# A change to a kernel

A Trainium2 kernel in Tile. Each change is traced through the code before it is run; then its result is given, and at the end why.

## The inputs

From the reference program:

~~~python
D_MODEL = 1024
BATCH = 1
SEQ = 2048
DEPTH = 1
D_MIX = D_MODEL
CONV_CH = D_MIX // 2
CONV_WIDTH = 31
FOX_HEADS = 8
FOX_HEAD_DIM = 64
FOX_WIDTH = FOX_HEADS * FOX_HEAD_DIM
Q_BLOCK = 128
N_MEM = 256
MEM_HEADS = 4
MEM_HEAD_DIM = 128
MEM_INNER = MEM_HEADS * MEM_HEAD_DIM
D_FF = 4 * D_MODEL
EPS = 1e-6
NEG_INF = -1e30
IN_COLS = 2 * CONV_CH + 3 * FOX_WIDTH + FOX_HEADS
kernel_name = "hymba_conformer_fox_sandwich_memory"
_drawn_inputs = setup_inputs
def setup_inputs(seed: int = 0) -> dict:
    key = jax.random.key(seed)
    ks = jax.random.split(key, 24)
    nrm = lambda k, shape, fan_in: jax.random.normal(k, shape, jnp.float32) * (fan_in ** -0.5)
    gain = lambda k, shape: 1.0 + 0.05 * jax.random.normal(k, shape, jnp.float32)
    small = lambda k, shape: 0.02 * jax.random.normal(k, shape, jnp.float32)
    L = DEPTH
    return {
        "x": jax.random.normal(ks[0], (BATCH, SEQ, D_MODEL), jnp.float32),
        "mem": jax.random.normal(ks[1], (BATCH, N_MEM, D_MODEL), jnp.float32),
        "norm_mix_pre": gain(ks[2], (L, D_MODEL)),
        "norm_mix_post": gain(ks[3], (L, D_MODEL)),
        "w_in": nrm(ks[4], (L, D_MODEL, IN_COLS), D_MODEL),
        "b_forget": jax.random.uniform(ks[5], (L, FOX_HEADS), jnp.float32, 1.0, 5.0),
        "conv_w": nrm(ks[6], (L, CONV_WIDTH, CONV_CH), CONV_WIDTH),
        "conv_b": small(ks[7], (L, CONV_CH)),
        "conv_ln_g": gain(ks[8], (L, CONV_CH)),
        "conv_ln_b": small(ks[9], (L, CONV_CH)),
        "w_out": nrm(ks[10], (L, D_MIX, D_MODEL), D_MIX),
        "norm_mem_pre": gain(ks[11], (L, D_MODEL)),
        "norm_mem_post": gain(ks[12], (L, D_MODEL)),
        "norm_memkv": gain(ks[13], (L, D_MODEL)),
        "w_mq": nrm(ks[14], (L, D_MODEL, MEM_INNER), D_MODEL),
        "w_mk": nrm(ks[15], (L, D_MODEL, MEM_INNER), D_MODEL),
        "w_mv": nrm(ks[16], (L, D_MODEL, MEM_INNER), D_MODEL),
        "w_mo": nrm(ks[17], (L, MEM_INNER, D_MODEL), MEM_INNER),
        "norm_mlp_pre": gain(ks[18], (L, D_MODEL)),
        "norm_mlp_post": gain(ks[19], (L, D_MODEL)),
        "w_up": nrm(ks[20], (L, D_MODEL, D_FF), D_MODEL),
        "w_down": nrm(ks[21], (L, D_FF, D_MODEL), D_FF),
    }
def setup_inputs(seed=0):
    import zlib
    import numpy as np
    out = dict(_drawn_inputs(seed))
    spreads = {}
    factors = {'conv_ln_b': 4.148}
    for name, (base, spread) in spreads.items():
        noise = np.random.default_rng([zlib.crc32(name.encode()), seed]).standard_normal(out[name].shape)
        drawn = base * np.exp(spread * noise) if base else spread * noise
        out[name] = __import__('jax').numpy.asarray(drawn.astype(out[name].dtype))
    for name, factor in factors.items():
        out[name] = (out[name] * factor).astype(out[name].dtype)
    return out
~~~

## The kernel

This version passes the check below. Parts that the changes do not touch are left out, as marked.

~~~python
from contextlib import ExitStack
import numpy as np
import concourse.bass as bass
import concourse.tile as tile
from concourse import mybir
from concourse._compat import with_exitstack
from concourse.masks import make_identity
F32 = mybir.dt.float32
F32R = mybir.dt.float32r
AF = mybir.ActivationFunctionType
ALU = mybir.AluOpType
AX = mybir.AxisListType
PSUM = bass.MemoryType.PSUM
DRAM = bass.MemoryType.DRAM
P = 128
S = 2048
D = 1024
KT = D // P
TC = 512
NCH = S // TC
HALF = 1024
NH = 8
DH = 64
CONV = 31
PAD = CONV - 1
CCH = 512
NMEM = 256
MH = 4
DFF = 4096
EPS = 1e-6
NEG = -1e30
QB = 256
BUFS = {
    "wr": 2, "wh": 2, "wl": 2, "xh": 1, "xl": 1,
    "mk": 6, "bk": 7, "vk": 1,
    "mu": 5, "bu": 2, "bp": 2,
    "ms": 4, "bs": 3, "vs": 3,
    "mm": 2, "sc": 2, "pt": 2, "o": 1, "stat": 1,
}
MAIN = dict(k="mk", u="mu", u2="mu", s="ms", ps="mm", tp="mm", pv="mm", w=("wh", "wl"))
SIDE = dict(k="bk", u="bu", u2="bp", s="bs", ps="sc", tp="pt", pv="o", w=("xh", "xl"))
class Trunk:
    def __init__(self, ctx, tc, ins, out):
        self.tc = tc
        self.nc = tc.nc
        self.i = ins
        self.out = out
        self.n = 0
        pool = lambda name, **kw: ctx.enter_context(tc.tile_pool(name=name, bufs=1, **kw))
        self.cpool = pool("const")
        self.sb = pool("sb")
        self.pp = pool("ps", space=PSUM)
        self.dr = pool("dr", space=DRAM)
    def _t(self, pool, shape, dt, tag, bufs, name):
        self.n += 1
        return pool.tile(shape, dt, name=f"{name}_{self.n}", tag=tag, bufs=bufs)
    def tile(self, tag, shape, dt=F32, name="t"):
        return self._t(self.sb, shape, dt, tag, BUFS[tag], name)
    def ps(self, tag, shape=(P, TC)):
        return self._t(self.pp, list(shape), F32, tag, BUFS[tag], tag)
    def st(self, shape, dt=F32, name="st"):
        return self._t(self.sb, shape, dt, "st", 16, name)
    def dram(self, shape, dt=F32, name="d"):
        self.n += 1
        return self.dr.tile(shape, dt, name=f"{name}_{self.n}", tag=f"{name}_{self.n}")
    def load(self, dst, src):
        self.nc.gpsimd.dma_start(dst, src)
    def store(self, dst, src):
        self.nc.sync.dma_start(dst, src)
    def add(self, out, a, b):
        self.nc.vector.tensor_tensor(out=out, in0=a, in1=b, op=ALU.add)
    def mul(self, out, a, b):
        self.nc.vector.tensor_tensor(out=out, in0=a, in1=b, op=ALU.mult)
    def split(self, hi, lo, x):
        self.nc.scalar.copy(hi, x)
        self.nc.vector.tensor_tensor(out=lo, in0=x, in1=hi.bitcast(F32), op=ALU.subtract)
    def scaled_split(self, hi, lo, x, s):
        self.nc.scalar.activation(hi, x, AF.Copy, scale=s)
        self.nc.vector.scalar_tensor_tensor(
            out=lo, in0=x, scalar=s, in1=hi.bitcast(F32), op0=ALU.mult, op1=ALU.subtract)
    def weight(self, src, shape, into=None, g=MAIN):
        raw = self.tile("wr", [P] + shape, F32, "wr")
        self.nc.sync.dma_start(raw, src)
        if into is None:
            hi, lo = [self.tile(t, [P] + shape, F32R, t) for t in g["w"]]
        else:
            hi, lo = into
        self.split(hi, lo, raw)
        return hi, lo
    def wtiles(self, src, g=MAIN):
        wh, wl = self.weight(src, [KT, P], g=g)
        return [(wh[:, k], wl[:, k]) for k in range(KT)]
    def mm3(self, ps, lhs, rhs, first=True, last=True):
        mm = self.nc.tensor.matmul
        n = len(lhs)
        for j, ((ah, al), (bh, bl)) in enumerate(zip(lhs, rhs)):
            mm(ps, ah, bh, start=first and j == 0, stop=False)
            mm(ps, ah, bl, start=False, stop=False)
            mm(ps, al, bh, start=False, stop=last and j == n - 1)
    def square_sum(self, ss, x, first, tag):
        if first:
            self.nc.scalar.activation(ss, x, AF.Square)
        else:
            sq = self.tile(tag, list(x.shape), name="sq")
            self.nc.scalar.activation(sq, x, AF.Square)
            self.add(ss, ss, sq)
    def token_mean(self, ss, ones, w=TC):
        ps = self.ps("stat")
        n = w // P
        for t in range(n):
            self.nc.tensor.matmul(ps[:, t : t + 1], ss[:, t * P : (t + 1) * P], ones[:, 0:1],
                                  start=True, stop=True)
        return ps[:, :n]
    def token_rstd(self, ss, ones, w=TC):
        m = self.token_mean(ss, ones, w)
        r = self.st([P, w // P], name="rstd")
        self.nc.scalar.activation(r, m, AF.Sqrt, bias=self.eps, scale=1.0)
        self.nc.vector.reciprocal(r, r)
        return r
    def spread(self, r, tag):
        n = r.shape[1]
        dg = self.tile(tag, [P, n, P], name="diag")
        self.mul(dg, self.ident.unsqueeze(1).to_broadcast([P, n, P]), r.unsqueeze(2).to_broadcast([P, n, P]))
        ps = self.ps("stat")
        self.nc.tensor.matmul(ps[:, : n * P], self.ones, dg.rearrange("p n q -> p (n q)"), start=True, stop=True)
        return ps[:, : n * P]
    @staticmethod
    def ktiles(hl):
        his, los = hl
        return [(his[k // 4][:, k % 4], los[k // 4][:, k % 4]) for k in range(KT)]
    def pair8(self, w, name, tags):
        ts = [self.tile(tag, [P, 4, w], F32R, name) for tag in tags]
        return ts[0::2], ts[1::2]
    def setup(self):
        nc, i = self.nc, self.i
        ct = lambda shape, name, dt=F32: self.cpool.tile(shape, dt, name=name)
        self.ident = ct([P, P], "ident")
        make_identity(nc, self.ident)
        self.ones = ct([P, P], "ones")
        nc.vector.memset(self.ones, 1.0)
        self.onesD = ct([P, 1], "onesD")
        nc.vector.memset(self.onesD, 1.0 / D)
        self.onesC = ct([P, P], "onesC")
        nc.vector.memset(self.onesC, 1.0 / CCH)
        self.eps = ct([P, 1], "eps")
        nc.vector.memset(self.eps, EPS)
        self.g = ct([P, 7, KT], "gains")
        self.cw = ct([P, 4, CONV], "convw")
        self.cvec = ct([P, 3, 4], "cvec")
        self.bf = ct([NH, 1], "bf")
        self.wf = ct([P, KT, 64], "wf", F32R)
        self.carry = ct([NH, 1], "carry")
        self.rs = {c: ct([P, NH, 4], f"rs{c}") for c in range(NCH)}
        self.d_u = [self.dram([P, PAD + S], name="du") for _ in range(4)]
        self.d_cu = [self.dram([P, 4, TC], name="dcu") for _ in range(NCH)]
        self.d_att = [[self.dram([P, TC], name="datt") for _ in range(NCH)] for _ in range(4)]
        self.d_k = [[self.dram([2, 2, DH, HALF], name="dk") for _ in range(2)] for _ in range(4)]
        self.d_q = [[self.dram([2, 2, DH, TC], name="dq") for _ in range(NCH)] for _ in range(4)]
        self.d_v = [self.dram([NH, P, 8, P], name="dv") for _ in range(2)]
        self.d_nc = [self.dram([NH, HALF], name="dnc") for _ in range(2)]
        self.d_rs = [self.dram([NH, TC], name="drs") for _ in range(NCH)]
        self.d_mk = self.dram([P, MH, 2, NMEM], name="dmk")
        self.d_mv = self.dram([P, 2, 2, MH * P], name="dmv")
        self.d_x1 = [self.dram([P, KT, TC], name="dx1") for _ in range(NCH)]
        self.d_x2 = [self.dram([P, KT, TC], name="dx2") for _ in range(NCH)]
    def setup_late(self):
        nc, i = self.nc, self.i
        self.load(self.cw, i["conv_w"])
        self.load(self.cvec, i["cvec"])
        self.load(self.bf, i["b_forget"])
        nc.vector.memset(self.wf.bitcast(F32), 0.0)
        raw = self.tile("vs", [P, KT, NH], name="wfraw")
        self.load(raw, i["w_f"])
        nc.scalar.copy(self.wf[:, :, 0:NH], raw)
        nc.vector.tensor_tensor(out=self.wf[:, :, 32 : 32 + NH], in0=raw,
                                in1=self.wf[:, :, 0:NH].bitcast(F32), op=ALU.subtract)
        z = self.st([P, PAD], name="zpad")
        nc.vector.memset(z, 0.0)
        for t in range(4):
            self.store(self.d_u[t][:, :PAD], z)
    def mem_load(self):
        m = [self.tile("bu", [P, 4, NMEM], name="mem") for _ in range(2)]
        for b in range(2):
            self.nc.sync.dma_start(m[b], self.i["mem"][4 * b : 4 * b + 4].rearrange("k p t -> p k t"))
        return m
    def x_load(self, c, dma, tag):
        xs = []
        for b in range(2):
            t = self.tile(tag, [P, 4, TC], name="x")
            dma(t, self.i["x"][4 * b : 4 * b + 4, :, c * TC : (c + 1) * TC].rearrange("k p t -> p k t"))
            xs.append(t)
        return xs
    def normed(self, out, xs, g, w, tags, stag="ms"):
        nc = self.nc
        ss = self.tile(stag, [P, w], name="nss")
        for k in range(KT):
            self.square_sum(ss, xs[k // 4][:, k % 4], k == 0, stag)
        yield 4
        r = self.spread(self.token_rstd(ss, self.onesD, w), stag)
        yield 1
        hl = self.pair8(w, "h", tags)
        for k in range(KT):
            x = xs[k // 4][:, k % 4]
            nc.vector.scalar_tensor_tensor(out=x, in0=x, scalar=g[:, k : k + 1], in1=r,
                                           op0=ALU.mult, op1=ALU.mult)
            if k % 2:
                sl = slice(k % 4 - 1, k % 4 + 1)
                self.split(hl[0][k // 4][:, sl], hl[1][k // 4][:, sl], xs[k // 4][:, sl])
                yield 2.4
        out.extend(self.ktiles(hl))
    def mem_stage(self, mt):
        nc, i = self.nc, self.i
        mk = self.tile("bk", [P, MH, 2, NMEM], F32R, name="mk")
# ... lines 214 to 220 left out
        mv = self.tile("bk", [P, 2, 2, MH * P], F32R, name="mv")
        pss = [self.ps("sc") for _ in range(2)]
# ... lines 223 to 232 left out
    def mix_in(self, h, ht, late=None):
# ... lines 234 to 239 left out
        for b in range(2):
            wv = []
            for q in range(2):
                wv.append([self.tile("mu", [P, 4, 256], F32R, name="wv") for _ in range(2)])
                self.weight(i["w_v"][b, q], [4, 256], wv[q])
            wk = [(wv[k // 4][0][:, k % 4], wv[k // 4][1][:, k % 4]) for k in range(KT)]
            for t in range(8):
# ... lines 247 to 249 left out
                v = self.tile("ms", [P, 4, 2, DH], F32R, name="v")
# ... lines 251 to 256 left out
    def glu(self, h, t, ht, late):
# ... lines 258 to 260 left out
        for j in range(2):
# ... lines 262 to 266 left out
            sig = self.tile("ms", [P, TC], name="sig")
# ... lines 268 to 284 left out
    def qk(self, h, t, ht):
        nc, i = self.nc, self.i
        for base in (12, 8):
            w = self.wtiles(i["w_in"][base + t])
            for j in range(2):
                ps = self.ps("mm")
                self.mm3(ps, w, ht[j])
                o = self.tile("mu", [P, 2, TC], F32R, name="qk")
# ... lines 293 to 298 left out
    def conv_push(self, c, t):
        nc = self.nc
        box = {}
        def begin():
            if t == 0:
                self.acc = self.tile("vk", [P, 4, TC], name="acc")
            box["u"] = u = self.tile("vs", [P, PAD + TC], name="cu")
            self.load(u, self.d_u[t][:, c * TC : (c + 1) * TC + PAD])
            nc.vector.tensor_scalar(
                out=self.acc[:, t], in0=u[:, 0:TC], scalar1=self.cw[:, t, 0:1],
                scalar2=self.cvec[:, 0, t : t + 1], op0=ALU.mult, op1=ALU.add)
        def tap(w):
            a = self.acc[:, t]
            nc.vector.scalar_tensor_tensor(
                out=a, in0=box["u"][:, w : w + TC], scalar=self.cw[:, t, w : w + 1], in1=a,
                op0=ALU.mult, op1=ALU.add)
# ... lines 315 to 319 left out
    def conv_norm(self, c):
        nc = self.nc
        acc = self.acc
        box = {}
        def mean():
            tot = self.tile("vs", [P, TC], name="tot")
            t2 = self.tile("vs", [P, TC], name="tot2")
            self.add(tot, acc[:, 0], acc[:, 1])
            self.add(t2, acc[:, 2], acc[:, 3])
            self.add(tot, tot, t2)
            box["mu"] = self.ps("stat")
            nc.tensor.matmul(box["mu"], self.onesC, tot, start=True, stop=True)
        def center(t):
            if t == 0:
                box["ss"] = self.tile("vs", [P, TC], name="lss")
            a = acc[:, t]
            nc.vector.tensor_tensor(out=a, in0=a, in1=box["mu"], op=ALU.subtract)
            self.square_sum(box["ss"], a, t == 0, "vs")
            if t == 3:
                box["r"] = self.token_rstd(box["ss"], self.onesC)
        def finish(t):
            if t == 0:
                box["r"] = self.spread(box["r"], "vs")
            a = acc[:, t]
            self.mul(a, a, box["r"])
            nc.scalar.activation(a, a, AF.Silu, bias=self.cvec[:, 2, t : t + 1],
                                 scale=self.cvec[:, 1, t : t + 1])
            if t == 3:
                self.store(self.d_cu[c], acc)
        self.bg.insert(0, (c, 1.8, mean))
        for t in range(4):
            self.bg.insert(1 + t, (c, 1.2, lambda t=t: center(t)))
        for t in range(4):
            self.bg.insert(5 + t, (c, 0.9, lambda t=t: finish(t)))
    def gate(self, h, ht):
        nc = self.nc
        W = HALF
        z, e, u, ln = [self.tile("mu", [NH, W], name="gate") for _ in range(4)]
# ... lines 358 to 369 left out
        nc.scalar.activation(e, e, AF.Exp, scale=-1.0)
# ... lines 371 to 384 left out
    def attend(self, chunks):
        nc = self.nc
        L = TC * (chunks[-1] + 1)
        small = L <= HALF
        pend = None
        for hd in range(NH):
            t, e = hd // 2, hd % 2
            if small:
                kv = self.tile("bk", [P, 2, L], F32R, name="kv")
                ks, v = kv[:, 0], kv[:, 1].rearrange("p (t d) -> p t d", d=P)
            else:
                ks = self.tile("bk", [P, L], F32R, name="ks")
                v = self.tile("bk", [P, L // P, P], F32R, name="vv")
            bias = self.tile("bk", [P, L], name="bias")
            for g in range((L + HALF - 1) // HALF):
                w = min(HALF, L - g * HALF)
                sl = slice(g * HALF, g * HALF + w)
                self.load(ks[:, sl], self.d_k[t][g][e, :, :, :w].rearrange("l d t -> (l d) t"))
                self.load(bias[:, sl], self.d_nc[g][hd : hd + 1, :w].to_broadcast([P, w]))
                self.load(v[:, 8 * g : 8 * g + w // P], self.d_v[g][hd, :, : w // P])
            for c in chunks:
                q = self.tile("bu", [P, 2, TC], F32R, name="q")
                for l in range(2):
                    for r in range(2):
                        self.load(q[r * DH : (r + 1) * DH, l], self.d_q[t][c][e, l])
                for b in range(TC // QB):
                    rows = []
                    sc = self.scores(c, hd, b, ks, bias, q, small, rows)
                    pv = self.values(*pend) if pend is not None else iter(())
                    for cost in sc:
                        yield cost
                        cost = next(sc, None)
                        if cost is not None:
                            yield cost
# ... lines 419 to 424 left out
        for c in chunks:
            flat = self.rs[c].rearrange("p a b -> p (a b)")
            nc.vector.reciprocal(flat, flat)
            ps = self.ps("stat")
            nc.tensor.transpose(ps[:32, :P], flat, self.ident)
            rt = self.tile("bs", [32, P], name="rt")
            nc.scalar.copy(rt, ps[:32, :P])
            self.store(self.d_rs[c].rearrange("a (b c) -> (a b) c", c=P), rt)
    def scores(self, c, hd, b, ks, bias, q, small, rows):
        nc = self.nc
        L = c * TC + (b + 1) * QB
        dg = self.tile("bs", [P, 2, QB], name="dg")
        nc.gpsimd.affine_select(
            out=dg, in_=bias[:, L - QB : L].unsqueeze(1).to_broadcast([P, 2, QB]),
            pattern=[[P, 2], [-1, QB]], compare_op=ALU.is_ge, fill=NEG, base=0, channel_multiplier=1)
        if small:
            pr = self.tile("bk", [P, 2, HALF], name="prow")
            rows += [pr[:, 0, :L], pr[:, 1, :L]]
        else:
            rows += [self.tile("bk", [P, L], name="prow") for _ in range(2)]
        mx = self.st([P, 2, 9], name="mx")
        for t in range(2):
            p = rows[t]
            qs = slice(b * QB + t * P, b * QB + (t + 1) * P)
            n = 0
            for k0 in range(0, L, TC):
                w = min(TC, L - k0)
                ps = self.ps("sc")
                nc.tensor.matmul(ps[:, :w], q[:, 0, qs], ks[:, k0 : k0 + w], start=True, stop=False)
                nc.tensor.matmul(ps[:, :w], q[:, 1, qs], ks[:, k0 : k0 + w], start=False, stop=True)
                d0 = max(L - QB, k0)
                parts = []
                if min(d0, k0 + w) > k0:
                    parts.append((k0, min(d0, k0 + w), bias[:, k0 : min(d0, k0 + w)]))
                if k0 + w == L:
                    parts.append((d0, L, dg[:, t]))
                for (a, z, bi) in parts:
                    nc.vector.tensor_tensor_reduce(
                        out=p[:, a:z], in0=ps[:, a - k0 : z - k0], in1=bi, op0=ALU.add, op1=ALU.max,
                        scale=1.0, scalar=-3e38, accum_out=mx[:, t, n : n + 1])
                    n += 1
                if k0 + w == L:
                    nm = mx[:, t, 8:9]
                    nc.vector.tensor_reduce(nm, mx[:, t, :n], axis=AX.X, op=ALU.max, negate=True)
                    nc.scalar.activation(p, p, AF.Exp, bias=nm, scale=1.0,
                                         accum_out=self.rs[c][:, hd, 2 * b + t : 2 * b + t + 1])
                yield 0.43 * w / TC
    def values(self, c, hd, b, prow, v):
        nc = self.nc
        L = c * TC + (b + 1) * QB
        e = hd % 2
        nk = L // P
        o = self.ps("o")[:, :QB]
        prev = None
        for k0 in range(0, nk + 2, 2):
            cur = None
            if k0 < nk:
# ... lines 482 to 486 left out
                pp = self.tile("bp", [P, 2, 2, QB], F32R, name="pp")
# ... lines 488 to 498 left out
        tmp = self.tile("bs", [P, QB], name="otmp")
        mine, other = slice(e * DH, (e + 1) * DH), slice((1 - e) * DH, (2 - e) * DH)
        nc.scalar.copy(tmp[mine], o[other])
        self.add(tmp[mine], o[mine], tmp[mine])
        self.store(self.d_att[hd // 2][c][mine, b * QB : (b + 1) * QB], tmp[mine])
    def take_y(self, ps, ys, f, g, ss, tag):
        self.nc.scalar.activation(ys[f // 4][:, f % 4], ps, AF.Copy, scale=g[:, f : f + 1])
        self.square_sum(ss, ps, f == 0, tag)
    def residual(self, g, ys, ss, xsrc, dst):
        r = self.token_rstd(ss, self.onesD)
        yield 1.5
        r = self.spread(r, g["s"])
        yield 1
        for k in range(KT):
            y = ys[k // 4][:, k % 4]
            x = self.tile(g["s"], [P, TC], name="xr")
            self.load(x, xsrc(k))
            self.mul(y, y, r)
            self.add(y, y, x)
            if k % 4 == 3:
                self.store(dst[:, k - 3 : k + 1], ys[k // 4])
            yield 1.2
    def mix_out(self, c, g):
        nc, i = self.nc, self.i
        hl = self.pair8(TC, "cat", [g["k"]] * 4)
        cu = self.tile(g["k"], [P, 4, TC], name="cu")
        self.load(cu, self.d_cu[c])
        self.split(hl[0][0], hl[1][0], cu)
        yield 2.2
        at = self.tile(g["k"], [P, 4, TC], name="at")
        for t in range(4):
            self.load(at[:, t], self.d_att[t][c])
            rb = self.tile(g["s"], [P, TC], name="rb")
            for e in range(2):
                self.load(rb[e * DH : (e + 1) * DH],
                          self.d_rs[c][2 * t + e : 2 * t + e + 1].to_broadcast([DH, TC]))
            self.mul(at[:, t], at[:, t], rb)
            if t % 2:
                sl = slice(t - 1, t + 1)
                self.split(hl[0][1][:, sl], hl[1][1][:, sl], at[:, sl])
                yield 2.4
        kt = self.ktiles(hl)
        ys = [self.tile(g["k"], [P, 4, TC], name="y") for _ in range(2)]
        ss = self.tile(g["s"], [P, TC], name="ss")
        for f in range(KT):
            w = self.wtiles(i["w_out"][f], g)
            ps = self.ps(g["ps"])
            self.mm3(ps, w, kt)
            self.take_y(ps, ys, f, self.g[:, 1], ss, g["s"])
            yield 5.2
        yield from self.residual(g, ys, ss, lambda k: i["x"][k, :, c * TC : (c + 1) * TC], self.d_x1[c])
        h2 = self.pair8(TC, "h2", [g["k"]] * 4)
        s2 = self.tile(g["s"], [P, TC], name="s2s")
        for k in range(KT):
            x = ys[k // 4][:, k % 4]
            self.scaled_split(h2[0][k // 4][:, k % 4], h2[1][k // 4][:, k % 4], x, self.g[:, 2, k : k + 1])
            self.square_sum(s2, x, k == 0, g["s"])
            yield 1.2
        sc = self.token_rstd(s2, self.onesD)
        nc.vector.tensor_scalar(out=sc, in0=sc, scalar1=float(P) ** -0.5, scalar2=None, op0=ALU.mult)
        yield from self.cross(c, h2, sc, g)
    def cross(self, c, h2, sc, g):
        nc, i = self.nc, self.i
        kt = self.ktiles(h2)
        q2 = [self.tile(g["k"], [P, 2, 2, TC], F32R, name="mq") for _ in range(2)]
        for f in range(MH):
            w = self.wtiles(i["w_mq"][f], g)
            ps = self.ps(g["ps"])
# ... lines 567 to 569 left out
        mk = self.tile(g["k"], [P, MH, 2, NMEM], F32R, name="mk2")
        self.load(mk, self.d_mk)
        mv = self.tile(g["k"], [P, 2, 2, MH * P], F32R, name="mv2")
        self.load(mv, self.d_mv)
        o2 = [self.tile(g["k"], [P, 2, 2, TC], F32R, name="mo") for _ in range(2)]
        os = []
        pend = None
        for hd in range(MH + 1):
            if hd < MH:
                q = q2[hd // 2][:, hd % 2]
                p = self.tile(g["u"], [P, 4, NMEM], name="mp")
                rsum = self.st([P, 4], name="rsum")
                for a in range(2):
                    ps = self.ps(g["ps"])
# ... lines 584 to 602 left out
            if pend is not None:
                pp, ph = pend
                pts = []
                for m in range(2):
# ... lines 607 to 609 left out
                    pt = self.tile(g["u2"], [P, 2, TC], F32R, name="mpt")
# ... lines 611 to 616 left out
                o = o2[ph // 2][:, ph % 2]
                self.split(o[:, 0], o[:, 1], ps)
                os.append((o[:, 0], o[:, 1]))
                yield 1.5
            if hd < MH:
                pend = (p, hd)
        ys = [self.tile(g["k"], [P, 4, TC], name="y2") for _ in range(2)]
        ss = self.tile(g["s"], [P, TC], name="ss2")
        for f2 in range(4):
            wh, wl = self.weight(i["w_mo"][f2], [2, MH, P], g=g)
            for e in range(2):
                f = 2 * f2 + e
                ps = self.ps(g["ps"])
                self.mm3(ps, [(wh[:, e, k], wl[:, e, k]) for k in range(MH)], os)
                self.take_y(ps, ys, f, self.g[:, 4], ss, g["s"])
                yield 2.6
        yield from self.residual(g, ys, ss, lambda k: self.d_x1[c][:, k], self.d_x2[c])
        self.x2[c] = ys
    def mlp_prep(self, c):
        nc = self.nc
        xs = self.x2.pop(c)
        hl = self.pair8(TC, "h3", ["mk"] * 4)
        ss = self.tile("ms", [P, TC], name="ss3")
        for k in range(KT):
            x = xs[k // 4][:, k % 4]
            self.scaled_split(hl[0][k // 4][:, k % 4], hl[1][k // 4][:, k % 4], x, self.g[:, 5, k : k + 1])
            self.square_sum(ss, x, k == 0, "ms")
            yield 1.3
        m = self.token_mean(ss, self.onesD)
        r4 = self.st([P, 4], name="r2")
        nc.vector.tensor_scalar(out=r4, in0=m, scalar1=EPS, scalar2=None, op0=ALU.add)
        nc.vector.reciprocal(r4, r4)
        self.h3[c] = (self.ktiles(hl), r4)
    def mlp(self, c, before=(), ahead=()):
        nc, i = self.nc, self.i
        before, ahead = iter(before), iter(ahead)
        ht, r4 = self.h3.pop(c)
        ys = [self.tile("mk", [P, 4, TC], name="yacc") for _ in range(2)]
        ssy = r2 = None
        def up(f):
            hid = self.tile("mu", [P, 2, TC], F32R, name="hid")
            w = self.wtiles(i["w_up"][f])
            ps = self.ps("mm")
            self.mm3(ps, w, ht)
            r = self.tile("ms", [P, TC], name="relu")
            nc.scalar.activation(r, ps, AF.Relu)
            self.mul(r, r, r)
            self.split(hid[:, 0], hid[:, 1], r)
            return hid[:, 0], hid[:, 1]
        nb = DFF // 512
        hids = []
        for f in range(5):
            hids.append(up(f))
            next(before, None)
            next(before, None)
            yield 5.2
        for _ in before:
            pass
        for blk in range(nb):
            cur, hids = hids[:4], hids[4:]
            if blk == nb - 1:
                r2 = self.tile("ms", [P, TC], name="r2b")
                nc.scalar.copy(r2, self.spread(r4, "ms"))
                ssy = self.tile("ms", [P, TC], name="ssy")
            for o2 in range(4):
                wh, wl = self.weight(i["w_down"][blk, o2], [2, 4, P])
                for e in range(2):
                    o = 2 * o2 + e
                    ps = self.ps("mm")
                    self.mm3(ps, [(wh[:, e, k], wl[:, e, k]) for k in range(4)], cur)
                    y = ys[o // 4][:, o % 4]
                    if blk == 0:
                        nc.scalar.copy(y, ps)
                    else:
                        self.add(y, ps, y)
                    if blk == nb - 1:
                        self.mul(y, y, r2)
                        self.square_sum(ssy, y, o == 0, "ms")
                if blk == nb - 1:
                    for _ in range(3):
                        next(ahead, None)
                yield 5.2
            for f in range(4 * blk + 5, min(4 * blk + 9, DFF // P)):
                hids.append(up(f))
                yield 5.2
        for _ in ahead:
            pass
        self.fin[c] = (ys, ssy)
    def mlp_out(self, c):
        nc = self.nc
        ys, ssy = self.fin.pop(c)
        r = self.spread(self.token_rstd(ssy, self.onesD), "ms")
        yield 1
        for f in range(KT):
            x2 = self.tile("ms", [P, TC], name="x2r")
            self.load(x2, self.d_x2[c][:, f])
            y = ys[f // 4][:, f % 4]
            nc.vector.scalar_tensor_tensor(out=y, in0=y, scalar=self.g[:, 6, f : f + 1], in1=r,
                                           op0=ALU.mult, op1=ALU.mult)
            self.add(y, y, x2)
            if f % 2:
                self.store(self.out[f - 1 : f + 1, :, c * TC : (c + 1) * TC].rearrange("k p t -> p k t"),
                           ys[f // 4][:, f % 4 - 1 : f % 4 + 1])
            yield 1
    def conv_flush(self, c):
        while self.bg and self.bg[0][0] <= c:
            self.bg.pop(0)[2]()
    def drive(self, main, side=(), ratio=1.0, bg=0.0, drain=True):
        side = iter(side)
        tm = ts = tb = 0.0
        for c in main:
            tm += c
            while ts < tm * ratio:
                s = next(side, None)
                if s is None:
                    break
                ts += s
            while self.bg and tb < (tm + ts) * bg:
                _, cost, fn = self.bg.pop(0)
                fn()
                tb += cost
        print("drive", round(tm), round(ts), len(self.bg))
        for s in side if drain else ():
            if s is None:
                break
            ts += s
            while self.bg and tb < (tm + ts) * bg:
                _, cost, fn = self.bg.pop(0)
                fn()
                tb += cost
        print("  drained", round(ts), len(self.bg))
    def run(self):
        nc = self.nc
        self.bg = []
        self.setup()
        self.h3, self.x2, self.fin = {}, {}, {}
        nc.sync.dma_start(self.g, self.i["gains"])
        xs = self.x_load(0, nc.sync.dma_start, "mk")
        mt, h = [], [[] for _ in range(NCH)]
        def chain(*gs):
            for g in gs:
                yield from g
        def norm(c, xs=None):
            if xs is None:
                xs = self.x_load(c, self.load, "bk")
            yield from self.normed(h[c], xs, self.g[:, 0], TC,
                                   ["mk"] * 4 if c % 2 == 0 else ["mk", "mk", "bk", "bk"])
        def mixer(c, g):
            self.conv_flush(c)
            yield from self.mix_out(c, g)
        def memory():
            m = self.mem_load()
            yield from self.normed(mt, m, self.g[:, 3], NMEM, ["mu"] * 4, "bs")
        self.drive(norm(0, xs))
        self.setup_late()
        n1 = norm(1)
        n2 = chain(norm(2), norm(3))
        self.drive(self.mix_in(0, h[:2], n1), bg=0.42)
        self.drive(memory())
        self.drive(self.mem_stage(mt), n2, ratio=1.0)
        self.drive(self.mix_in(1, h[2:]), self.attend([0, 1]), ratio=0.4, bg=0.3)
        done = set()
        def tail():
            yield from self.attend([2])
            for c in (1, 2, 3):
                if c > 1:
                    yield from self.attend([3]) if c == 2 else ()
                yield from mixer(c, SIDE)
                done.add(c)
                while c in self.x2:
                    yield None
        side = tail()
        def prep(c):
            while c not in done:
                next(side)
            yield from self.mlp_prep(c)
        self.drive(mixer(0, MAIN), side, ratio=0.3, bg=0.05, drain=False)
        self.drive(self.mlp_prep(0))
        self.drive(self.mlp(0, (), prep(1)), side, ratio=0.8, bg=0.2, drain=False)
        self.drive(self.mlp(1, self.mlp_out(0), prep(2)), side, ratio=0.98, bg=0.2, drain=False)
        self.drive(self.mlp(2, self.mlp_out(1), prep(3)), side, ratio=0.55, bg=0.2)
        self.drive(self.mlp(3, self.mlp_out(2)))
        self.drive(self.mlp_out(3))
@with_exitstack
def trunk_kernel(ctx: ExitStack, tc: tile.TileContext, *args):
    ins = dict(zip(_NAMES, args))
    Trunk(ctx, tc, ins, args[len(_NAMES)]).run()
_NAMES = ["x", "mem", "gains", "w_in", "w_v", "w_f", "b_forget", "conv_w", "cvec", "w_out",
          "w_mq", "w_mk", "w_mv", "w_mo", "w_up", "w_down"]
def _layout(a):
    tr = lambda w, *s: np.asarray(w)
    f = {n: np.asarray(v)[0] for n, v in a.items()}
    def cols(w):
        k, n = w.shape
        return w.reshape(k // P, P, n // P, P).transpose(2, 1, 0, 3)
    def vec(v):
        return v.reshape(-1, P).T
    L = {}
# ... lines 815 to 834 left out
def kernel(**inputs):
# ... lines 836 to 839 left out
    for name, a in _layout(inputs).items():
        arrays[f"in_{name}_dram"] = a
        args.append(nc.dram_tensor(f"in_{name}_dram", a.shape, mybir.dt.from_np(a.dtype), kind="ExternalInput").ap())
    args.append(nc.dram_tensor("out_0_dram", (KT, P, S), F32, kind="ExternalOutput").ap())
# ... lines 844 to 849 left out
~~~

## The check

Each version is built for the chip and then run in the instruction-level simulator with its race detector on. The run must end, and the outputs must be finite and agree with the reference within bounds. A version can fail by a data race, a semaphore race, a deadlock, NaN or inf, wrong values, a read of memory that it has not written, or a refusal by the build. The simulator fills memory that was never written with NaN and refuses most reads of bytes that still belong to an earlier tile. Tile gives a tile its slot at its first write; tiles of one tag take their slots in the order in which the code first writes them, while other ready work may be reordered; a deadlock over slots is found when the kernel is built.

## Change 1, to the kernel above

~~~diff
--- before.py
+++ after.py
@@ -34,11 +34,12 @@
     "wr": 2, "wh": 2, "wl": 2, "xh": 1, "xl": 1,
     "mk": 6, "bk": 7, "vk": 1,
     "mu": 5, "bu": 2, "bp": 2,
-    "ms": 4, "bs": 3, "vs": 3,
+    "ms": 4, "bs": 3, "vs": 3, "row": 3,
     "mm": 2, "sc": 2, "pt": 2, "o": 1, "stat": 1,
 }
 MAIN = dict(k="mk", u="mu", u2="mu", s="ms", ps="mm", tp="mm", pv="mm", w=("wh", "wl"))
 SIDE = dict(k="bk", u="bu", u2="bp", s="bs", ps="sc", tp="pt", pv="o", w=("xh", "xl"))
+LOG = lambda *a: None
 class Trunk:
     def __init__(self, ctx, tc, ins, out):
         self.tc = tc
@@ -104,25 +105,33 @@
             sq = self.tile(tag, list(x.shape), name="sq")
             self.nc.scalar.activation(sq, x, AF.Square)
             self.add(ss, ss, sq)
-    def token_mean(self, ss, ones, w=TC):
+    def token_rstd(self, ss, scale):
+        ps = self.ps("stat")
+        for t in range(4):
+            self.nc.tensor.matmul(ps[:, t : t + 1], ss[:, t * P : (t + 1) * P], self.sel[0][:, 0, 0:1],
+                                  start=True, stop=True)
+        r = self.st([P, 4], name="rstd")
+        self.nc.scalar.activation(r, ps[:, :4], AF.Sqrt, bias=self.eps, scale=1.0)
+        self.nc.vector.reciprocal(r, r)
+        return r
+    def row_mean(self, ss, sel, w=TC):
         ps = self.ps("stat")
         n = w // P
         for t in range(n):
-            self.nc.tensor.matmul(ps[:, t : t + 1], ss[:, t * P : (t + 1) * P], ones[:, 0:1],
-                                  start=True, stop=True)
-        return ps[:, :n]
-    def token_rstd(self, ss, ones, w=TC):
-        m = self.token_mean(ss, ones, w)
-        r = self.st([P, w // P], name="rstd")
-        self.nc.scalar.activation(r, m, AF.Sqrt, bias=self.eps, scale=1.0)
+            self.nc.tensor.matmul(ps[:n, :P], sel[:, t, :n], ss[:, t * P : (t + 1) * P],
+                                  start=t == 0, stop=t == n - 1)
+        return ps[:n, :P]
+    def row_rstd(self, ss, sel, w=TC):
+        r = self.tile("row", [4, P], name="row")[: w // P]
+        self.nc.scalar.activation(r, self.row_mean(ss, sel, w), AF.Sqrt, bias=self.eps[: w // P], scale=1.0)
         self.nc.vector.reciprocal(r, r)
         return r
-    def spread(self, r, tag):
-        n = r.shape[1]
-        dg = self.tile(tag, [P, n, P], name="diag")
-        self.mul(dg, self.ident.unsqueeze(1).to_broadcast([P, n, P]), r.unsqueeze(2).to_broadcast([P, n, P]))
+    def spread(self, r):
+        n = r.shape[0]
         ps = self.ps("stat")
-        self.nc.tensor.matmul(ps[:, : n * P], self.ones, dg.rearrange("p n q -> p (n q)"), start=True, stop=True)
+        for t in range(n):
+            self.nc.tensor.matmul(ps[:, t * P : (t + 1) * P], self.ident[:n, t : t + 1].to_broadcast([n, P]), r,
+                                  start=True, stop=True)
         return ps[:, : n * P]
     @staticmethod
     def ktiles(hl):
@@ -136,10 +145,15 @@
         ct = lambda shape, name, dt=F32: self.cpool.tile(shape, dt, name=name)
         self.ident = ct([P, P], "ident")
         make_identity(nc, self.ident)
-        self.ones = ct([P, P], "ones")
+        self.ones = ct([P, 1], "ones")
         nc.vector.memset(self.ones, 1.0)
-        self.onesD = ct([P, 1], "onesD")
-        nc.vector.memset(self.onesD, 1.0 / D)
+        self.sel = []
+        for n, v in (("selD", 1.0 / D), ("selC", 1.0 / CCH)):
+            t = ct([P, 4, 4], n)
+            nc.vector.memset(t, 0.0)
+            for j in range(4):
+                nc.vector.memset(t[:, j, j : j + 1], v)
+            self.sel.append(t)
         self.onesC = ct([P, P], "onesC")
         nc.vector.memset(self.onesC, 1.0 / CCH)
         self.eps = ct([P, 1], "eps")
@@ -153,7 +167,7 @@
         self.rs = {c: ct([P, NH, 4], f"rs{c}") for c in range(NCH)}
         self.d_u = [self.dram([P, PAD + S], name="du") for _ in range(4)]
         self.d_cu = [self.dram([P, 4, TC], name="dcu") for _ in range(NCH)]
-        self.d_att = [[self.dram([P, TC], name="datt") for _ in range(NCH)] for _ in range(4)]
+        self.d_att = [self.dram([4, P, TC], name="datt") for _ in range(NCH)]
         self.d_k = [[self.dram([2, 2, DH, HALF], name="dk") for _ in range(2)] for _ in range(4)]
         self.d_q = [[self.dram([2, 2, DH, TC], name="dq") for _ in range(NCH)] for _ in range(4)]
         self.d_v = [self.dram([NH, P, 8, P], name="dv") for _ in range(2)]
@@ -174,7 +188,7 @@
         nc.scalar.copy(self.wf[:, :, 0:NH], raw)
         nc.vector.tensor_tensor(out=self.wf[:, :, 32 : 32 + NH], in0=raw,
                                 in1=self.wf[:, :, 0:NH].bitcast(F32), op=ALU.subtract)
-        z = self.st([P, PAD], name="zpad")
+        z = self.tile("vs", [P, PAD], name="zpad")
         nc.vector.memset(z, 0.0)
         for t in range(4):
             self.store(self.d_u[t][:, :PAD], z)
@@ -196,7 +210,7 @@
         for k in range(KT):
             self.square_sum(ss, xs[k // 4][:, k % 4], k == 0, stag)
         yield 4
-        r = self.spread(self.token_rstd(ss, self.onesD, w), stag)
+        r = self.spread(self.row_rstd(ss, self.sel[0], w))
         yield 1
         hl = self.pair8(w, "h", tags)
         for k in range(KT):
@@ -336,10 +350,10 @@
             nc.vector.tensor_tensor(out=a, in0=a, in1=box["mu"], op=ALU.subtract)
             self.square_sum(box["ss"], a, t == 0, "vs")
             if t == 3:
-                box["r"] = self.token_rstd(box["ss"], self.onesC)
+                box["r"] = self.row_rstd(box["ss"], self.sel[1])
         def finish(t):
             if t == 0:
-                box["r"] = self.spread(box["r"], "vs")
+                box["r"] = self.spread(box["r"])
             a = acc[:, t]
             self.mul(a, a, box["r"])
             nc.scalar.activation(a, a, AF.Silu, bias=self.cvec[:, 2, t : t + 1],
@@ -404,9 +418,8 @@
                 self.load(v[:, 8 * g : 8 * g + w // P], self.d_v[g][hd, :, : w // P])
             for c in chunks:
                 q = self.tile("bu", [P, 2, TC], F32R, name="q")
-                for l in range(2):
-                    for r in range(2):
-                        self.load(q[r * DH : (r + 1) * DH, l], self.d_q[t][c][e, l])
+                for r in range(2):
+                    self.load(q[r * DH : (r + 1) * DH], self.d_q[t][c][e].rearrange("l d t -> d l t"))
                 for b in range(TC // QB):
                     rows = []
                     sc = self.scores(c, hd, b, ks, bias, q, small, rows)
@@ -442,7 +455,7 @@
             rows += [pr[:, 0, :L], pr[:, 1, :L]]
         else:
             rows += [self.tile("bk", [P, L], name="prow") for _ in range(2)]
-        mx = self.st([P, 2, 9], name="mx")
+        mx = self.st([P, 2, 8], name="mx")
         for t in range(2):
             p = rows[t]
             qs = slice(b * QB + t * P, b * QB + (t + 1) * P)
@@ -464,7 +477,7 @@
                         scale=1.0, scalar=-3e38, accum_out=mx[:, t, n : n + 1])
                     n += 1
                 if k0 + w == L:
-                    nm = mx[:, t, 8:9]
+                    nm = mx[:, t, 7:8]
                     nc.vector.tensor_reduce(nm, mx[:, t, :n], axis=AX.X, op=ALU.max, negate=True)
                     nc.scalar.activation(p, p, AF.Exp, bias=nm, scale=1.0,
                                          accum_out=self.rs[c][:, hd, 2 * b + t : 2 * b + t + 1])
@@ -500,43 +513,39 @@
         mine, other = slice(e * DH, (e + 1) * DH), slice((1 - e) * DH, (2 - e) * DH)
         nc.scalar.copy(tmp[mine], o[other])
         self.add(tmp[mine], o[mine], tmp[mine])
-        self.store(self.d_att[hd // 2][c][mine, b * QB : (b + 1) * QB], tmp[mine])
+        self.store(self.d_att[c][hd // 2, mine, b * QB : (b + 1) * QB], tmp[mine])
     def take_y(self, ps, ys, f, g, ss, tag):
         self.nc.scalar.activation(ys[f // 4][:, f % 4], ps, AF.Copy, scale=g[:, f : f + 1])
         self.square_sum(ss, ps, f == 0, tag)
-    def residual(self, g, ys, ss, xsrc, dst):
-        r = self.token_rstd(ss, self.onesD)
+    def residual(self, ys, ss, xs, dst):
+        r = self.row_rstd(ss, self.sel[0])
         yield 1.5
-        r = self.spread(r, g["s"])
+        r = self.spread(r)
         yield 1
         for k in range(KT):
             y = ys[k // 4][:, k % 4]
-            x = self.tile(g["s"], [P, TC], name="xr")
-            self.load(x, xsrc(k))
             self.mul(y, y, r)
-            self.add(y, y, x)
+            self.add(y, y, xs[k // 4][:, k % 4])
             if k % 4 == 3:
                 self.store(dst[:, k - 3 : k + 1], ys[k // 4])
             yield 1.2
     def mix_out(self, c, g):
         nc, i = self.nc, self.i
-        hl = self.pair8(TC, "cat", [g["k"]] * 4)
         cu = self.tile(g["k"], [P, 4, TC], name="cu")
         self.load(cu, self.d_cu[c])
-        self.split(hl[0][0], hl[1][0], cu)
-        yield 2.2
         at = self.tile(g["k"], [P, 4, TC], name="at")
-        for t in range(4):
-            self.load(at[:, t], self.d_att[t][c])
-            rb = self.tile(g["s"], [P, TC], name="rb")
-            for e in range(2):
-                self.load(rb[e * DH : (e + 1) * DH],
-                          self.d_rs[c][2 * t + e : 2 * t + e + 1].to_broadcast([DH, TC]))
-            self.mul(at[:, t], at[:, t], rb)
-            if t % 2:
-                sl = slice(t - 1, t + 1)
-                self.split(hl[0][1][:, sl], hl[1][1][:, sl], at[:, sl])
-                yield 2.4
+        self.load(at, self.d_att[c].rearrange("t p n -> p t n"))
+        rb = self.tile(g["k"], [P, 4, TC], name="rb")
+        for e in range(2):
+            self.load(rb[e * DH : (e + 1) * DH],
+                      self.d_rs[c].rearrange("(t e) n -> e t n", e=2)[e : e + 1].to_broadcast([DH, 4, TC]))
+        yield 1
+        hl = self.pair8(TC, "cat", [g["k"]] * 4)
+        for b in range(2):
+            if b == 1:
+                self.mul(at, at, rb)
+            self.split(hl[0][b], hl[1][b], (cu, at)[b])
+            yield 2.3
         kt = self.ktiles(hl)
         ys = [self.tile(g["k"], [P, 4, TC], name="y") for _ in range(2)]
         ss = self.tile(g["s"], [P, TC], name="ss")
@@ -546,7 +555,8 @@
             self.mm3(ps, w, kt)
             self.take_y(ps, ys, f, self.g[:, 1], ss, g["s"])
             yield 5.2
-        yield from self.residual(g, ys, ss, lambda k: i["x"][k, :, c * TC : (c + 1) * TC], self.d_x1[c])
+        xs = self.x_load(c, self.load, g["k"])
+        yield from self.residual(ys, ss, xs, self.d_x1[c])
         h2 = self.pair8(TC, "h2", [g["k"]] * 4)
         s2 = self.tile(g["s"], [P, TC], name="s2s")
         for k in range(KT):
@@ -554,7 +564,7 @@
             self.scaled_split(h2[0][k // 4][:, k % 4], h2[1][k // 4][:, k % 4], x, self.g[:, 2, k : k + 1])
             self.square_sum(s2, x, k == 0, g["s"])
             yield 1.2
-        sc = self.token_rstd(s2, self.onesD)
+        sc = self.token_rstd(s2, self.sel[0])
         nc.vector.tensor_scalar(out=sc, in0=sc, scalar1=float(P) ** -0.5, scalar2=None, op0=ALU.mult)
         yield from self.cross(c, h2, sc, g)
     def cross(self, c, h2, sc, g):
@@ -622,6 +632,9 @@
                 pend = (p, hd)
         ys = [self.tile(g["k"], [P, 4, TC], name="y2") for _ in range(2)]
         ss = self.tile(g["s"], [P, TC], name="ss2")
+        xs = [self.tile(g["k"], [P, 4, TC], name="x1") for _ in range(2)]
+        for b in range(2):
+            self.load(xs[b], self.d_x1[c][:, 4 * b : 4 * b + 4])
         for f2 in range(4):
             wh, wl = self.weight(i["w_mo"][f2], [2, MH, P], g=g)
             for e in range(2):
@@ -630,11 +643,11 @@
                 self.mm3(ps, [(wh[:, e, k], wl[:, e, k]) for k in range(MH)], os)
                 self.take_y(ps, ys, f, self.g[:, 4], ss, g["s"])
                 yield 2.6
-        yield from self.residual(g, ys, ss, lambda k: self.d_x1[c][:, k], self.d_x2[c])
+        yield from self.residual(ys, ss, xs, self.d_x2[c])
         self.x2[c] = ys
     def mlp_prep(self, c):
         nc = self.nc
-        xs = self.x2.pop(c)
+        xs = self.x2[c]
         hl = self.pair8(TC, "h3", ["mk"] * 4)
         ss = self.tile("ms", [P, TC], name="ss3")
         for k in range(KT):
@@ -642,11 +655,11 @@
             self.scaled_split(hl[0][k // 4][:, k % 4], hl[1][k // 4][:, k % 4], x, self.g[:, 5, k : k + 1])
             self.square_sum(ss, x, k == 0, "ms")
             yield 1.3
-        m = self.token_mean(ss, self.onesD)
-        r4 = self.st([P, 4], name="r2")
-        nc.vector.tensor_scalar(out=r4, in0=m, scalar1=EPS, scalar2=None, op0=ALU.add)
+        r4 = self.tile("row", [4, P], name="r2")
+        nc.vector.tensor_scalar(out=r4, in0=self.row_mean(ss, self.sel[0]), scalar1=EPS, scalar2=None, op0=ALU.add)
         nc.vector.reciprocal(r4, r4)
         self.h3[c] = (self.ktiles(hl), r4)
+        self.x2.pop(c)
     def mlp(self, c, before=(), ahead=()):
         nc, i = self.nc, self.i
         before, ahead = iter(before), iter(ahead)
@@ -676,7 +689,7 @@
             cur, hids = hids[:4], hids[4:]
             if blk == nb - 1:
                 r2 = self.tile("ms", [P, TC], name="r2b")
-                nc.scalar.copy(r2, self.spread(r4, "ms"))
+                nc.scalar.copy(r2, self.spread(r4))
                 ssy = self.tile("ms", [P, TC], name="ssy")
             for o2 in range(4):
                 wh, wl = self.weight(i["w_down"][blk, o2], [2, 4, P])
@@ -705,15 +718,20 @@
     def mlp_out(self, c):
         nc = self.nc
         ys, ssy = self.fin.pop(c)
-        r = self.spread(self.token_rstd(ssy, self.onesD), "ms")
+        r = self.spread(self.row_rstd(ssy, self.sel[0]))
         yield 1
+        xs = []
+        def fetch(f):
+            xs.append(self.tile("ms", [P, TC], name="x2r"))
+            self.load(xs[f], self.d_x2[c][:, f])
+        fetch(0)
         for f in range(KT):
-            x2 = self.tile("ms", [P, TC], name="x2r")
-            self.load(x2, self.d_x2[c][:, f])
+            if f + 1 < KT:
+                fetch(f + 1)
             y = ys[f // 4][:, f % 4]
             nc.vector.scalar_tensor_tensor(out=y, in0=y, scalar=self.g[:, 6, f : f + 1], in1=r,
                                            op0=ALU.mult, op1=ALU.mult)
-            self.add(y, y, x2)
+            self.add(y, y, xs[f])
             if f % 2:
                 self.store(self.out[f - 1 : f + 1, :, c * TC : (c + 1) * TC].rearrange("k p t -> p k t"),
                            ys[f // 4][:, f % 4 - 1 : f % 4 + 1])
@@ -735,7 +753,7 @@
                 _, cost, fn = self.bg.pop(0)
                 fn()
                 tb += cost
-        print("drive", round(tm), round(ts), len(self.bg))
+        LOG("drive", round(tm), round(ts), len(self.bg))
         for s in side if drain else ():
             if s is None:
                 break
@@ -744,7 +762,7 @@
                 _, cost, fn = self.bg.pop(0)
                 fn()
                 tb += cost
-        print("  drained", round(ts), len(self.bg))
+        LOG("  drained", round(ts), len(self.bg))
     def run(self):
         nc = self.nc
         self.bg = []
@@ -790,7 +808,7 @@
             while c not in done:
                 next(side)
             yield from self.mlp_prep(c)
-        self.drive(mixer(0, MAIN), side, ratio=0.3, bg=0.05, drain=False)
+        self.drive(mixer(0, MAIN), side, ratio=0.6, bg=0.05, drain=False)
         self.drive(self.mlp_prep(0))
         self.drive(self.mlp(0, (), prep(1)), side, ratio=0.8, bg=0.2, drain=False)
         self.drive(self.mlp(1, self.mlp_out(0), prep(2)), side, ratio=0.98, bg=0.2, drain=False)
~~~

### Trace

1. Hunks in order.
- `BUFS` gains `"row": 3`; `LOG` added.
- `token_rstd` rewritten; new `row_mean`, `row_rstd`, `spread(r)` on PSUM tag `stat` (1 slot).
- `ones` becomes [P,1]; `onesD` replaced by `sel[0]`, `sel[1]`, each [P,4,4].
- `d_att` becomes one [4,P,TC] per chunk.
- `zpad` moves to `vs`.
- `normed`, `conv_norm` use the row forms.
- `q` is loaded in 2 DMAs instead of 4.
- `mx` [P,2,8], `nm` at 7:8.
- `values` stores to the new `d_att`.
- `residual` takes whole `xs` tiles.
- `mix_out`: `cu`, `at`, `rb` (now [P,4,TC], tag `g["k"]`) loaded before `hl`; `x_load` into `g["k"]`.
- `cross`: two `x1` tiles in `g["k"]`.
- `mlp_prep`: `r4` in `row`, late `pop`.
- `mlp`, `mlp_out`: row spread, `x2r` fetched one ahead in `ms`.
- Prints removed; first mixer ratio 0.6.

2. Does `row_mean` give the per-token mean? `sel[:, t, :n]` is [128,n] with only column t equal to v. With rhs `ss[:, t*128:(t+1)*128]`, row t of `ps[:n,:128]` gets v times the partition sum, other rows get 0. Trip t=0 has `start=True`; trips 1..n-1 add onto the same columns in quadrant 0. The Trainium skill, "PSUM — Partial Sum Buffer", states that the first matmul clears the bits and later ones add where a write set them. So all n rows end right, for n=4 and n=2 (NMEM). The activation reads PSUM partitions 0..n-1 with `eps[:n]`, all starting at partition 0.

3. Does `spread` broadcast correctly? lhsT `ident[:n, t:t+1]` broadcast to [n,128] has row t all ones; out[m,j] = r[t,j], which is token t*128+j. Each matmul has start and stop on its own 128 columns; clearing bits leaves earlier data in place. Whether a stride-0 stationary operand is accepted, the Trainium skill does not say; this stays open. `token_rstd` uses `sel[0][:,0,0:1]` = 1/D on every partition, the same value as `onesD`. Any use of `ones` or `onesD` in unseen lines is not guessed at.

4. `mx`: the largest n is at L=2048: k0 = 0, 512, 1024 give one part each; k0=1536 gives [1536,1792) and the diagonal. n=5, indices 0..4; `nm` at 7 does not overlap them.

5. Layouts. `d_q[t][c][e]` is [2,64,512]; "l d t -> d l t" gives [64,2,512], matching `q[r*64:(r+1)*64]`. `d_rs` "(t e) n -> e t n" picks head 2t+e for partitions e*64.., as the old loop did. `d_att[c]` "t p n -> p t n" matches `at[:, t]`; `values` writes index `hd // 2`, half `mine`, both b.

6. Slots of `mk` (6) in `mixer(0, MAIN)`, entry. `pair8` returns hi = ts[0], ts[2], lo = ts[1], ts[3]. First writes: cu(1), at(2), rb(3); b=0 writes ts0(4), ts1(5); b=1 writes ts2(6), ts3(7th tile). `cu` is last read by the b=0 subtract, which needs only ts0 and ts1, so its slot frees for ts3. `rb` frees after the `mul`, `at` after the split. Then 4 `cat` + 2 `y` = 6. The `x_load` tiles take `cat` slots once the last `mm3` of f=7 has read them; that needs only `ys`, which are seated. `h2` (4) plus `ys` (2) needs the two x tiles gone; `residual` reads them without needing `h2`. Six suffice so far.

7. Slots of `mk` at the end of `cross`, MAIN. `o2` is two tiles, read through `os` by every `mm3` up to f=7. After the head loop `q2`, `mk2`, `mv2` are free. Live: 2 `mo` + 2 `x1` + 2 `y2` = 6. It fits exactly. Then `mlp_prep(0)` needs 4 `h3` with 2 `y2`: `mo` is free after f=7, `x1` after `residual`, so this fits as well. The head loop is partly left out; the `x1` loads come after it in code.

8. Slots of `bk` (7) in SIDE. In `tail`, `attend([2])` finishes before `mixer(1)`. `while c in self.x2: yield None` holds the side until the pop. With the late pop, `attend([3])` is traced only after `mlp_prep(1)` has issued all reads of `ys`. Peak in the mixer is the same 6 as steps 6 and 7, under 7. During `mixer(0, MAIN)` the side uses `bk`, not `mk`. Entry to `tail` with `done`: `prep(c)` loops `next(side)` until c is done, then `self.x2[c]` exists. For c=0, `mlp_prep(0)` reads and pops `x2[0]`; nothing waits on it.

9. Is the single `stat` bank held across yields by a spread result while another stream takes it? This held before too, so it is traced. In `residual`, `r = spread(r)` is PSUM and is read by eight VectorE `mul`s with yields between. Another stream may trace `ps("stat")` meanwhile; its matmul waits for the release, after the last `mul`. A cycle needs those `mul`s to depend on the waiting stream. The old loop needed an `xr` slot per trip; the new one needs only `xs` and `ys`, already seated. One dependence is removed. `row_mean` is released by the activation into `r` in `row`, and `spread` then takes the bank.

10. Slots of `row` (3). Long holders: `r4`, from `mlp_prep(c)` until `blk == nb-1` of `mlp(c)`. `prep(c+1)` runs through `ahead` inside that last block, after `spread(r4)`, so one `r4` is live at a time. Short holders: `residual`'s `r` (one yield), `conv_norm`'s `box["r"]` between `center(3)` and `finish(0)`, `mlp_out`'s and `normed`'s (no yield). Worst case: `r4` + side `r` + conv `r` = 3, then `mlp_out` wants a fourth while holding `stat` from `row_mean`, and the holders need `stat` to spread. Can all three be open? The side's `mixer(c)` starts with `conv_flush(c)`; conv for a later chunk may still be in `bg`. It needs the side paused at `yield 1.5`, `bg` paused between `center(3)` and `finish(0)`, and the first `next(before)` at the very start of `mlp`. At that point the side has just finished `mixer(c)` (`done`), or is past it by at most one main step of about 5 units, far from a `residual`. Holders are `r4` and perhaps conv: 2, so the third slot is free. The case without `mlp_out`: `r4` + conv + side = 3 fits.

11. Slots of `ms` (4) in `mlp_out`, run as `before` among `up(f)`. Live: `ssy` until `row_mean`, then `xs[f]`, `xs[f+1]`, and one `relu` per `up`: 3. `xs[f]` is written by `fetch(f)` before `add` reads it; at f=7 no fetch, `xs[7]` came at f=6. `r2` of the earlier `mlp` is released at its last `mul`. `ss3` is released in `row_mean`.

12. Space. `row` adds 512 B × 3 = 1.5 KiB per partition; `sel` 128 B; `ones` shrinks by about 0.5 KiB. The `st` maximum falls from 120 B (`zpad`) to 64 B (`mx`), which over 16 slots may save up to about 1 KiB. The new `k` tiles are 8 KiB, the size of the tag. Net growth is near zero; the total cannot be formed.

13. Weighing. Values match in steps 2 to 5. Slot counts fit, `mk` exactly at 6. The riskiest new access is the broadcast lhsT in `spread`, whose arithmetic is closed by `self.ident[:n, t : t + 1]` but whose acceptance is open; next is the exact fit of `mk` in `cross`, closed by `ys`, `xs` and `o2` summing to 6. A build refusal or a slot deadlock is possible, neither follows from the printed lines. The forecast is a pass.

Verdict before the run: it passes the check (chance of passing: 62 in 100).

### Result

The version passed the check.

## Why change 1 passed

A near version deadlocked:

~~~text
DeadlockException: Deadlock detected!
Tile y_3162_18099 (needed by I-18270, InstActivation from kernel.py::518) is waiting for a slot of tag 'bk' of pool 'sb' (bufs=7); all of that tag's slots are held by cat_3157_18089, cat_3158_18090, cat_3159_18091, cat_3160_18092, y2_2971_16968, y2_2972_16969, y_3161_18098.
Tile xh_3199_18346 (needed by I-18348, InstTensorCopy from kernel.py::76) is waiting for a slot of tag 'xh' of pool 'sb' (bufs=1); all of that tag's slots are held by xh_3194_18311.
Tile sc_3196_18315 (needed by I-18316, InstMatmult from kernel.py::98) is waiting for a slot of tag 'sc' of pool 'ps' (bufs=2); all of that tag's slots are held by sc_3186_18245, sc_3191_18280.
[cut]
~~~

From that version to this one:

~~~diff
--- before.py
+++ after.py
@@ -648,5 +648,5 @@
     def mlp_prep(self, c):
         nc = self.nc
-        xs = self.x2.pop(c)
+        xs = self.x2[c]
         hl = self.pair8(TC, "h3", ["mk"] * 4)
         ss = self.tile("ms", [P, TC], name="ss3")
@@ -660,4 +660,5 @@
         nc.vector.reciprocal(r4, r4)
         self.h3[c] = (self.ktiles(hl), r4)
+        self.x2.pop(c)
     def mlp(self, c, before=(), ahead=()):
         nc, i = self.nc, self.i
~~~

The place that deadlocked is tag `bk` (7 slots). A SIDE mixer needs 4 `cat` + 2 `y` = 6. The previous chunk's two `y2` tiles stay held until `mlp_prep` has read them, which makes 8. The guard is in the code: `while c in self.x2: yield None` in `tail`, now released by `self.x2.pop(c)` as the last line of `mlp_prep`, after every read of `xs` is traced.

In the near version the pop came first, and `mlp_prep` advances only three steps per `o2`. The side moved on in between. The message counts four `cat`, `y2_2971_16968`, `y2_2972_16969` and `y_3161_18098`, seven in all, with `y_3162_18099` (first written at f=4) waiting. This is likely `mixer(3)`, which has no `attend` before it. `sc` and `xh` back up behind it. The message is cut; the cycle likely closes through `wr`, shared with the main stream, and the `ms` tiles that `mlp_prep` writes after the main stream's.

The kernel before the change also popped early with the same count. Pacing likely protected it: with `ratio=0.3` the side stalled less and had fewer arrears for `while ts < tm * ratio` to make up (not run).

The trace in hindsight. Step 8 decided it by naming the late pop, though it tested only `attend([3])`, not `mixer(3)` directly after `mixer(2)`; step 13 ranked this risk nowhere.

Step 10 is false in "past it by at most one main step of about 5 units". The pop falls on the ninth `next(ahead)`, at o2=2, so two main yields follow, and `drive` makes up arrears; the near version's side reached f=7 (`xh_3199_18346`), 42 units into a mixer, and the numbers from `y_3162_18099` on leave no room for a main-stream tile in between. `row` sufficed, but not by that argument.

The result settles that build and simulator accept the broadcast lhsT and that `mk` fits in 6; the chip is not run. Steps 3 and 7 rested on left-out lines.

To carry over. When interleaved generators share a pool tag, check that the flag releasing one stream is cleared only after the other has traced its last read of the handed-over tiles; where it is cleared earlier, add those tiles to the next stage's peak against `bufs`. A change of pacing ratio can expose an over-count that passed before.
